# A change to a kernel

A Trainium2 kernel in raw Bass. Each change is traced through the code before it is run; then its result is given, and at the end why.

## The inputs

From the reference program:

~~~python
D_MODEL = 1024
BATCH = 1
SEQ = 128
DEPTH = 2
DEC_BATCH = 1
DEC_SEQ = 512
PAST_LEN = 128
GRID_W = 64
HEAD_DIM = 64
N_RET_HEADS = 8
N_NA_HEADS = 8
RET_WIDTH = N_RET_HEADS * HEAD_DIM
NA_WIDTH = N_NA_HEADS * HEAD_DIM
MIX_WIDTH = RET_WIDTH + NA_WIDTH
IN_WIDTH = 4 * RET_WIDTH + 3 * NA_WIDTH
D_FF = 2816
CONV_W = 3
CHUNK = 128
NA_KH_MAX = 8
NA_KW = 16
NA_QB = 16
NA_KB = 2 * NA_KW
ATTN_QBLOCK = 128
ROPE_BASE = 10000.0
EPS = 1e-6
NEG_INF = -1e9
kernel_name = "hymba_retention_natten_prefix_dit"
_drawn_inputs = setup_inputs
def setup_inputs(seed: int = 0) -> dict:
    key = jax.random.key(seed)
    ks = jax.random.split(key, 24)
    f32 = jnp.float32
    def nrm(k, shape, scale):
        return scale * jax.random.normal(k, shape, f32)
    decay_base = jnp.log(jnp.power(2.0, 5.0 + jnp.arange(N_RET_HEADS, dtype=f32)) - 1.0)
    return {
        'x_prompt': nrm(ks[0], (BATCH, SEQ, D_MODEL), 1.0),
        'x_sample': nrm(ks[1], (DEC_BATCH, DEC_SEQ, D_MODEL), 1.0),
        'c': nrm(ks[2], (DEC_BATCH, D_MODEL), 1.0),
        'cache_na_k': nrm(ks[3], (DEC_BATCH, DEPTH, PAST_LEN, N_NA_HEADS, HEAD_DIM), 1.0),
        'cache_na_v': nrm(ks[4], (DEC_BATCH, DEPTH, PAST_LEN, N_NA_HEADS, HEAD_DIM), 1.0),
        'state_ret_fwd': nrm(ks[5], (DEC_BATCH, DEPTH, N_RET_HEADS, HEAD_DIM, HEAD_DIM), 0.5),
        'state_ret_bwd': nrm(ks[6], (DEC_BATCH, DEPTH, N_RET_HEADS, HEAD_DIM, HEAD_DIM), 0.5),
        'c_ctx': nrm(ks[7], (D_MODEL,), 1.0),
        'ada_w': nrm(ks[8], (DEPTH, D_MODEL, 6 * D_MODEL), 0.5 * D_MODEL ** -0.5),
        'ada_b': nrm(ks[9], (DEPTH, 6 * D_MODEL), 0.02),
        'g_pre_mix': 1.0 + nrm(ks[10], (DEPTH, D_MODEL), 0.05),
        'g_post_mix': 1.0 + nrm(ks[11], (DEPTH, D_MODEL), 0.05),
        'g_pre_ffn': 1.0 + nrm(ks[12], (DEPTH, D_MODEL), 0.05),
        'g_post_ffn': 1.0 + nrm(ks[13], (DEPTH, D_MODEL), 0.05),
        'w_in': nrm(ks[14], (DEPTH, D_MODEL, IN_WIDTH), D_MODEL ** -0.5),
        'ret_decay_fwd': decay_base + nrm(ks[15], (DEPTH, N_RET_HEADS), 0.1),
        'ret_decay_bwd': decay_base + nrm(ks[16], (DEPTH, N_RET_HEADS), 0.1),
        'na_rpb': nrm(ks[17], (DEPTH, N_NA_HEADS, 2 * NA_KH_MAX - 1, 2 * NA_KW - 1), 0.5),
        'w_out': nrm(ks[18], (DEPTH, MIX_WIDTH, D_MODEL), MIX_WIDTH ** -0.5),
        'w_up': nrm(ks[19], (DEPTH, D_MODEL, 2 * D_FF), D_MODEL ** -0.5),
        'conv_w': nrm(ks[20], (DEPTH, CONV_W, 2 * D_FF), CONV_W ** -0.5),
        'conv_b': nrm(ks[21], (DEPTH, 2 * D_FF), 0.02),
        'w_down': nrm(ks[22], (DEPTH, D_FF, D_MODEL), D_FF ** -0.5),
    }
def setup_inputs(seed=0):
    import zlib
    import numpy as np
    out = dict(_drawn_inputs(seed))
    spreads = {}
    factors = {'state_ret_fwd': 8.0, 'state_ret_bwd': 8.0, 'conv_b': 5.187}
    for name, (base, spread) in spreads.items():
        noise = np.random.default_rng([zlib.crc32(name.encode()), seed]).standard_normal(out[name].shape)
        drawn = base * np.exp(spread * noise) if base else spread * noise
        out[name] = jnp.asarray(drawn.astype(out[name].dtype))
    for name, factor in factors.items():
        out[name] = (out[name] * factor).astype(out[name].dtype)
    return out
~~~

## The kernel

This version passes the check below. Parts that the changes do not touch are left out, as marked.

~~~python
from contextlib import ExitStack
import numpy as np
import concourse.bass as bass
from concourse import mybir
F32 = mybir.dt.float32
F32R = mybir.dt.float32r
ACT = mybir.ActivationFunctionType
ALU = mybir.AluOpType
AX = mybir.AxisListType
P = 128
D = 1024
DEPTH = 2
# ... lines 13 to 15 left out
NT = TOK // P
TH = 2 * P
GAP = 2
TZ = TOK + 2 * GAP
MZ = TOK + GAP
HZ = TZ // 2
# ... lines 22 to 26 left out
H = 8
# ... lines 28 to 31 left out
W = 512
NB_IN = 7
W_IN_COL = [0, 1, 2, 3, 6, 5, 4]
B_TOK = 5
# ... lines 36 to 38 left out
SCALE = DH ** -0.5
# ... lines 40 to 94 left out
PAIRS = [(g, i) for g in range(GROUPS) for i in range(NQB)]
# ... lines 96 to 118 left out
def build(nc, t):
    with ExitStack() as ctx:
# ... lines 121 to 135 left out
        with ExitStack() as s:
            gb_ffn = sb("gb_ffn", [P, 2, W], F32, s)
# ... lines 138 to 158 left out
        rstd = sb("rstd", [P, NT])
# ... lines 160 to 166 left out
        with ExitStack() as s:
            mz = sb("mz", [P, 2, 2, MZ], F32R, s)
            ada_junk = sb("ada_junk", [P, D], F32, s)
# ... lines 170 to 197 left out
        with ExitStack() as s:
            xn = sb("xn", [P, 2, D], F32, s)
            zt = sb("zt", [P, W], F32, s)
            sq = sb("sq", [P, D], F32, s)
            with ExitStack() as s2:
                tf = sb("tf", [P, 2, KD, P], F32, s2)
                lead = sb("lead", [P, KD, 1024], F32, s2)
                xl = sb("xl", [P, NT, D], F32, s2)
                cond_row = sb("cond_row", [1, 2 * D], F32, s2)
                ones = sb("ones", [1, P], F32, s2)
                cond_T = sb("cond_T", [P, KD, 2], F32, s2)
            with ExitStack() as s2:
                s_sum = sb("s_sum", [P, 3, HP, HZ], F32, s2)
            y_mix = sb("y_mix", [P, NT, W], F32, s)
            gb_mix = sb("gb_mix", [P, 2, D], F32, s)
# ... lines 213 to 230 left out
        bank = [ctx.enter_context(nc.psum_tensor(f"bank{i}", [P, 512], F32)) for i in range(8)]
        PER, PRIME, LEAD = {}, {}, {}
        def counted(name, per, prime=0, lead=0):
            s_ = sem(name)
            PER[s_], PRIME[s_], LEAD[s_] = per, prime, lead
            return s_
# ... lines 237 to 247 left out
        y_out = sem("y_out")
# ... lines 249 to 268 left out
        norm_mod = counted("norm_mod", 2 * NT)
        norm_mod2 = counted("norm_mod2", 2 * NT)
# ... lines 271 to 315 left out
        gates_in = counted("gates_in", 16 * 5)
        y_done = counted("y_done", 4 * (NT - 1))
        y_sq = counted("y_sq", 4 * NT)
        y_copied = counted("y_copied", 2 * NT)
        y_base = counted("y_base", 2)
# ... lines 321 to 326 stand in the diff
        conv_done = counted("conv_done", G_UP, 4)
        silu_done = counted("silu_done", KF)
        m_done = counted("m_done", KF, 2)
        mhi_done = counted("mhi_done", KF + KT_KEPT)
# ... lines 331 to 337 stand in the diff
        t2_done = counted("t2_done", NSP)
        t3_done = counted("t3_done", NSP)
        t4_done = counted("t4_done", NSP)
        blk_hi = counted("blk_hi", PROD * NSP)
        blk_lo = counted("blk_lo", 5 * NSP)
# ... lines 343 to 348 left out
        gates = nc.dram_tensor("gates", [DEPTH, 2, 2, D], F32, kind="Internal").ap()
        na_v = nc.dram_tensor("na_v", [DEPTH, TOK, W], F32, kind="Internal").ap()
        block = ctx.enter_context(nc.Block())
        def at(s_, layer, n):
            return layer * PER[s_] + (n + PRIME[s_] + LEAD[s_])
# ... lines 354 to 364 left out
        IN_BANKS = [(0, 4, 1, 5, 2), (3, 6, 0, 4, 1), (5, 2, 3, 6, 0), (5, 4, 6, 7, 0), (5, 4, 6, 7, 0)]
        DOWN_BANKS = IN_BANKS[0]
# ... lines 367 to 371 left out
        MIX_TILES = (1, 2, 3, 4, 0)
        MIX_BANKS = [6, 7, 7, 7, 7]
        KQ_BANKS = [(4, 5), (6, 7), (0, 1), (2, 3), (4, 5), (0, 1), (2, 3), (6, 7)]
        NA_S = [(0, 1), (2, 3)]
# ... lines 376 to 381 left out
        out_bank = [[0, 1, 2, 3, 4], [5, 6, 7, 4, 5]]
# ... lines 383 to 406 left out
        def h_part(r, k):
            return h_all[:, HP * k:HP * (k + 1), HZ * r:HZ * (r + 1)]
# ... lines 409 to 415 left out
        def _(sp_):
            def column(h, i):
                before = LEAD_COLS[0][i]
                if h and before in LEAD_PE:
                    sp_.wait_ge(lead_pe, LEAD_PE.index(before) + 1)
                elif h:
                    sp_.wait_ge(ada_part, LEAD_DVE.index(before) + 1)
                    sp_.wait_ge(lead_dve, LEAD_DVE.index(before) + 1)
                sp_.dma_start(lead[:, i, :], t["lead"][KD * h + i]).then_inc(lead_full[i], 16)
            def weight(g):
                sp_.wait_ge(raw_free[g], 1)
                sp_.dma_start(raw[:, g, :], t["stream"][g, 0:1, :, :].rearrange("o p n -> p (o n)")).then_inc(raw_full[g], 16)
            def tokens(tt):
                src = t["xs"][(tt - 1) * P:tt * P, :] if tt else t["xp"]
                sp_.dma_start(x[:, tt, :], src).then_inc(x_in[tt], 16)
            def stream(layer, first, last):
                with sp_.Fori(first, last) as r:
                    rnd = sp_.snap(r + layer * ROUNDS) if layer else r
                    for s in range(SLOTS):
                        src = t["stream"][s, bass.ds(rnd, 1), :, :].rearrange("o p n -> p (o n)")
                        sp_.wait_ge(raw_free[s], rnd + 1)
                        sp_.dma_start(raw[:, s, :], src).then_inc(raw_full[s], 16)
            sp_.dma_start(cond_row[:], t["cond"]).then_inc(cond_in, 16)
            sp_.dma_start(cond_T[:], t["cond_T"]).then_inc(cond_T_in, 16)
# ... lines 440 to 442 left out
            sp_.dma_start(ident[:], t["ident"]).then_inc(ident_in, 16)
            for i in range(4, KD):
                column(0, i)
            sp_.wait_ge(primed, 1)
            tokens(1)
            weight(0)
            sp_.dma_start(par[:], t["par"]).then_inc(gains_in, 16)
# ... lines 450 to 461 left out
            for dst, src in [(rope[:], t["rope"]), (dist[:], t["dist"]), (qpos[:], t["qpos"]),
                             (kpos[:], t["kpos"]), (masks[:], t["masks"])]:
                sp_.dma_start(dst, src).then_inc(const_in, 16)
            for layer in range(DEPTH):
                lay = slice(layer, layer + 1)
                for dst, src in [(dec[:, 0, :], t["dec_f"][lay].to_broadcast([P, H])),
                                 (dec[:, 1, :], t["dec_b"][lay].to_broadcast([P, H])),
                                 (st0[:], t["st0"][lay].rearrange("o p n -> p (o n)")),
                                 (ctx_kT[:], t["ctx_kT"][lay].rearrange("o p n -> p (o n)")),
                                 (ctx_v[:, :, 0:DH], t["ctx_v"][lay].rearrange("o p h d -> (o p) h d"))]:
# ... lines 472 to 481 stand in the diff
        @block.gpsimd
        def _(pool):
            for n, (s_, k) in enumerate((s_, k) for s_, k in PRIME.items() if k):
                pool.memset(prime[:, n:n + 1], 0.0).then_inc(s_, k)
            pool.memset(ones[:], 1.0).then_inc(ones_done, 1)
# ... lines 487 to 489 left out
            def exponents(dst, d):
                return pool.tensor_tensor(
                    dst, dist[:, d, :].unsqueeze(1).unsqueeze(1).to_broadcast([P, 2, HP, P]),
                    lg[:, d, :].rearrange("p (i e) -> p e i", e=2).unsqueeze(3).to_broadcast([P, 2, HP, P]), ALU.mult)
            for layer in range(DEPTH):
                def decayed(dst, tt, d):
                    return pool.tensor_tensor(dst, tm[:, tt, :].rearrange("p (h d) -> p h d", h=H),
                                              kdec[:, d, :].unsqueeze(2).to_broadcast([P, H, DH]), ALU.mult)
# ... lines 498 to 503 left out
                for dst, tt in ((kdc[:], 0), (kdf[:, 0], 2), (kdf[:, 1], 3)):
                    decayed(dst, tt, 0).then_inc(kd_done, 1)
# ... lines 506 to 508 left out
                pool.tensor_tensor(dtab[:], dtab[:], pr[:, 0], ALU.add).then_inc(dt_lin, 1)
# ... lines 510 to 514 left out
                pool.tensor_tensor(dtab[:], dtab[:], ident[:].unsqueeze(1).unsqueeze(1).to_broadcast([P, 2, HP, P]),
                                   ALU.add).then_inc(dt_done, 1)
                for a in range(HP):
                    pool.wait_ge(bias_in[a], at(bias_in[a], layer, 16))
                    for h in (2 * a, 2 * a + 1):
                        for c0, n, m0 in VARIANTS:
                            part = bias[:, h, c0:c0 + n * CG * ROWS].rearrange("p (g r c) -> p g r c", g=n, c=CG)
                            i_ = pool.tensor_tensor(
                                part, part,
                                masks[:, m0 * CG:(m0 + n) * CG].rearrange("p (g c) -> p g c", c=CG).unsqueeze(2)
                                .to_broadcast([P, n, ROWS, CG]), ALU.add)
                    i_.then_inc(bias_done, 1)
                def first_sum(i, e):
# ... lines 528 to 530 left out
                    pool.tensor_tensor(g_, g_, a_, ALU.subtract).then_inc(t1_done, 1)
                def second_sum(i, e):
                    pool.wait_ge(t1_done, at(t1_done, layer, nth(i, e) + 1))
                    pool.tensor_tensor(spare(e), raw[:, 2 * e + 1, W:2 * W], raw[:, 2 * e + 1, 0:W],
                                       ALU.subtract).then_inc(t2_done, 1)
                def third_sum(i, e):
# ... lines 537 to 539 left out
                    pool.tensor_tensor(a_, spare(e), a_, ALU.subtract).then_inc(t3_done, 1)
                def fourth_sum(i, e):
                    pool.wait_ge(t3_done, at(t3_done, layer, nth(i, e) + 1))
                    pool.tensor_tensor(spare(e), spare(e), raw[:, 2 * e, W:2 * W], ALU.subtract).then_inc(t4_done, 1)
                def gated(q, e):
                    pool.wait_ge(silu_done, at(silu_done, layer, q + 1))
                    t_ = m[:, bass.ds(q, 1), :]
                    pool.tensor_tensor(t_, t_, cvg[:, e:e + 1, :], ALU.mult).then_inc(m_done, 1)
                pool.wait_ge(mix_lo, at(mix_lo, layer, NT + GROUPS))
                pool.memset(h_all[:, :, P:P + GAP], 0.0)
                pool.memset(h_all[:, :, MZ:TZ], 0.0).then_inc(pad_done, 1)
                pool.wait_ge(raw_free[3], at(raw_free[3], layer, S_UP0 // 4 + 1))
                first_sum(1, 0)
# ... lines 553 to 561 stand in the diff
                gated(0, 0)
                third_sum(1, 1)
                fourth_sum(1, 1)
                with pool.Fori(1, NSP // 2) as i:
                    for e in range(2):
                        pool.wait_ge(c_sum, at(c_sum, layer, 5 * nth(i, e) + 5))
# ... lines 568 to 578 left out
        def half_done(w, n, tt, layer):
            if tt < NT - 1:
                return y_done, at(y_done, layer, (NT - 1) * (2 * w + n) + tt + 1)
            last = W_DOWN0 + G_HALF * (n + 1) if w else W_OUT0 + 4 * (n + 1)
            return w_used, at(w_used, layer, last)
# ... lines 584 to 587 left out
        def x_ready(w, tt, layer):
            return at(x_done, layer, NT * w + tt + 1 - NT)
# ... lines 590 to 613 left out
        def _(act):
# ... lines 615 to 625 left out
            def row_squares(w, tt, layer):
                i = NT * w + tt
                act.wait_ge(x_done, x_ready(w, tt, layer))
                act.activation(sq[:], x[:, tt, :], ACT.Square, accum_out=ssq[:, 0, tt:tt + 1]).then_inc(pre_sq, 1)
                act.wait_ge(pre_sq, at(pre_sq, layer, i + 1))
                act.activation(std[:, tt:tt + 1], ssq[:, 0, tt:tt + 1], ACT.Sqrt, bias=eps[:],
                               scale=1.0 / D).then_inc(pre_std, 1)
            def scaled(w, tt, layer):
# ... lines 634 to 637 left out
                act.activation(xn[:, i % 2, :], x[:, tt, :], ACT.Copy, scale=rstd[:, tt:tt + 1]).then_inc(norm_x, 1)
            def modulate(w, tt, layer):
# ... lines 640 to 651 left out
                i_.then_inc(norm_mod2, 1)
            def high(w, tt, layer):
                i = NT * w + tt
                act.wait_ge(norm_mod, at(norm_mod, layer, i + 1))
                act.wait_ge(norm_mod2, at(norm_mod2, layer, i + 1))
# ... lines 657 to 675 left out
            def qk_evac(b, tts, layer):
                dst, scale = (kT, 1.0) if b else (qT, SCALE)
                if layer and tts[0] == 0:
                    act.wait_ge(kv_out, at(kv_out, layer - 1, 48))
                for tt in tts:
                    act.wait_ge(qk_tp, at(qk_tp, layer, NT * qk_blocks.index(b) + tt + 1))
                    act.activation(dst[:, :, tt * P:(tt + 1) * P], blk(bank[qk_bank(b, tt)][:]), ACT.Copy,
# ... lines 683 to 711 left out
            def kq_evac(b, a, layer):
                j = HP * (b - B_TOK) + a
                lo, hi = (bank[i] for i in KQ_BANKS[j])
                dst, scale = (kT, 1.0) if b == B_TOK else (qT, SCALE)
# ... lines 716 to 719 left out
                act.activation(dst[:, a, 0:P], lo[:, 0:P], ACT.Copy, scale=scale)
                for r0, r1, src in ((0, 2, lo[:, P + GAP:TH + GAP]), (2, ROWS, hi[:, 0:TOK - TH])):
                    if b == B_TOK:
                        out = dst[:, a, P:TOK].rearrange("p (g r c) -> p g r c", g=NG, c=CG)[:, :, r0:r1, :]
# ... lines 724 to 728 left out
            def tile_squares(w, n, tt, layer):
                b = DOWN_BANKS[tt] if w else out_bank[n][tt]
                i = 2 * NT * w + NT * n + tt
                act.wait_ge(*half_done(w, n, tt, layer))
                act.activation((sq_ffn if w else sq)[:, 0:W], bank[b][:], ACT.Square,
                               accum_out=ssq[:, n, tt:tt + 1]).then_inc(y_sq, 1)
                act.wait_ge(y_sq, at(y_sq, layer, i + 1))
                if n == 1:
                    act.wait_ge(y_base, at(y_base, layer, w + 1))
                    act.activation(std[:, tt:tt + 1], ssq[:, 1, tt:tt + 1], ACT.Sqrt, bias=base[:, tt:tt + 1],
                                   scale=1.0 / D).then_inc(post_std, 1)
# ... lines 740 to 840 left out
            def lead_scaled(tt):
                act.wait_ge(pre_rstd, tt + 1)
                act.activation(xl[:, tt, :], x[:, tt, :], ACT.Copy, scale=rstd[:, tt:tt + 1]).then_inc(norm_x, 1)
            def lead_modulate(h, tt):
# ... lines 845 to 853 left out
                i_.then_inc(norm_mod2, 1)
            def lead_high(h, tt):
                if (h, tt) in MOD_ACT:
                    act.wait_ge(norm_mod2, MOD_ACT.index((h, tt)) + 1)
                else:
                    act.wait_ge(norm_mod, MOD_DVE.index((h, tt)) + 1)
# ... lines 860 to 888 left out
            for layer in range(DEPTH):
                for b in range(NB_IN):
# ... lines 891 to 930 left out
                    for tt in range(NT):
# ... lines 932 to 936 left out
                        src = bank[in_bank(b, tt)][:]
                        if b == 3:
                            act.activation(sg[:, tt, :], src, ACT.Silu).then_inc(in_copied, 1)
                            continue
                        dst = vt[:, tt].rearrange("p h d -> p (h d)") if b == 2 else vn[:, tt, :]
                        act.activation(dst, src, ACT.Copy).then_inc(in_copied, 1)
# ... lines 943 to 951 left out
                def exponentials(i, e):
# ... lines 953 to 955 left out
                    src, scale = (bank[NA_S[i % 2][e]][:, 0:P], 1.0) if g == HP else (sp[:, i % 2, e, 0:n], -1.0)
                    act.activation(sp[:, i % 2, e, 0:n], src, ACT.Exp, bias=nmax[:, i % 2, e:e + 1], scale=scale,
# ... lines 958 to 964 left out
                for i in range(NPU + 3):
# ... lines 966 to 979 left out
                    if i >= 6 and i % 4 == 2:
                        g = (i - 6) // 4
                        act.wait_ge(na_n, at(na_n, layer, g + 1))
                        src = nao[:, g % 2, :]
                        if g == HP:
                            act.activation(aT_hi[:, HP:KD, 0:P], blk(src), ACT.Copy).then_inc(mix_hi, 1)
                        else:
                            act.activation(query_order(aT_hi[:, HP + g, P + GAP:MZ]),
                                           src.rearrange("p (j r c) -> p j r c", j=NQB, c=CB), ACT.Copy).then_inc(mix_hi, 1)
                act.wait_ge(mix_lo, at(mix_lo, layer, NT + GROUPS))
                load_gates(0, gb_mix, layer)
# ... lines 991 to 1000 left out
                def load_ffn_gates(n):
                    for c in range(2):
                        act.dma_start(gb_ffn[:, c, :], gates[layer:layer + 1, 1, c, n * W:(n + 1) * W].to_broadcast([P, W])
# ... lines 1004 to 1007 left out
                def column_mid(i, e, g):
# ... lines 1009 to 1018 left out
                    if g:
                        act.wait_ge(m_done, at(m_done, layer, q - 1))
                    bias_ = par[:, bass.ds(q + (layer * NPAR + C_CB + g * KF), 1)]
                    act.activation(column_out(g, e, q, 0, n0), bank[lo][:, 0:n0], ACT.Identity, bias=bias_, scale=tap(1, g, q, layer))
                    act.activation(column_out(g, e, q, n0, MZ), bank[hi][:, 0:MZ - n0], ACT.Identity, bias=bias_,
# ... lines 1024 to 1030 stand in the diff
                def block_high(n, i, e, first=False):
                    if n in (0, 4):
                        act.wait_ge(*pair_full(2 * e, i, layer))
                    elif n == 6:
                        act.wait_ge(*pair_full(2 * e + 1, i, layer))
                    else:
# ... lines 1037 to 1047 left out
                def down_high(n, kt, dst):
                    act.wait_ge(m_done, at(m_done, layer, kt + 1))
                    act.activation(dst, m[:, kt, :], ACT.Copy).then_inc(mhi_done, 1)
# ... lines 1051 to 1128 left out
                if layer + 1 < DEPTH:
# ... lines 1130 to 1133 left out
        def _(dve):
            def split_lo(g, layer):
                s, n = stream_of(g), width(g)
                dve.wait_ge(hi_done, at(hi_done, layer, g + 1))
                dve.tensor_tensor(w_lo[:, g % 4, 0:n], raw[:, s % 4, 0:n], w_hi[:, g % 4, 0:n].bitcast(F32),
                                  ALU.subtract).then_inc(raw_free[s % 4], 1)
            def ada_start(col, layer):
                return 0.0 if col < ADA_FIRST else par[:, layer * NPAR + C_AB + col:layer * NPAR + C_AB + col + 1]
            def ada_first(col, layer):
# ... lines 1143 to 1146 left out
                dve.tensor_tensor_reduce((ada_junk if col < ADA_FIRST else ada_sq)[:], raw[:, s % 4, :], cond[:, 0, :], 1.0, ada_start(col, layer), ALU.mult,
                                         ALU.add, mod[:, col, 0:1]).then_inc(ada_part, 1)
            def ada_second(col, layer):
                slot = stream_ada(col) % 4
                src = raw[:, slot, :]
                dve.tensor_tensor_reduce(src, src, cond[:, 1, :], 1.0, ada_start(col, layer), ALU.mult, ALU.add,
# ... lines 1153 to 1156 left out
            def times_gain(f0, c0, plus, layer):
                c0 += layer * NPAR
                return dve.scalar_tensor_tensor(mod[:, f0:f0 + KD, :], mod[:, f0:f0 + KD, :], plus,
                                                par[:, c0:c0 + KD].unsqueeze(2).to_broadcast([P, KD, 2]),
                                                ALU.add, ALU.mult)
            def row_scale(w, tt, layer):
                i = NT * w + tt
                dve.wait_ge(pre_std, at(pre_std, layer, i + 1))
                dve.reciprocal(rstd[:, tt:tt + 1], std[:, tt:tt + 1]).then_inc(pre_rstd, 1)
            def modulate(w, tt, layer):
# ... lines 1167 to 1169 left out
                for k in range(KV):
                    sc, sh = gain(k, w, 1 if tt else 0)
                    src = bank[tp_banks(w, tt)[k // HP]][:, k % HP * P:(k % HP + 1) * P]
                    i_ = dve.tensor_scalar(h_all[:, k, toks(tt)] if w else tf[:, i % 2, k, :], src, sc, sh, ALU.mult, ALU.add)
                i_.then_inc(norm_mod, 1)
            def low(w, tt, layer):
                i = NT * w + tt
                dve.wait_ge(norm_hi, at(norm_hi, layer, i + 1))
                if w:
                    dve.tensor_tensor(aT_lo[:, :, toks_gap(tt)], h_all[:, :, toks_gap(tt)], aT_hi[:, :, toks_gap(tt)].bitcast(F32),
                                      ALU.subtract).then_inc(norm_lo, 1)
# ... lines 1181 to 1183 left out
                dve.tensor_tensor(aT_lo[:, :, toks(tt)], tf[:, i % 2], aT_hi[:, :, toks(tt)].bitcast(F32),
                                  ALU.subtract).then_inc(norm_lo, 1)
            def mod_pre(layer):
# ... lines 1187 to 1189 left out
                dve.tensor_tensor(mod[:, 0:ADA_FIRST, :], mod[:, 0:ADA_FIRST, :],
                                  par[:, p + C_AB:p + C_AB + ADA_FIRST].unsqueeze(2).to_broadcast([P, ADA_FIRST, 2]),
                                  ALU.add).then_inc(mod_done, 1)
                dve.wait_ge(mod_done, at(mod_done, layer, 1))
                times_gain(KD, C_GM, 1.0, layer).then_inc(mod_done, 1)
            def decays(layer):
# ... lines 1196 to 1201 left out
                dve.tensor_scalar(T[0], T[2], 2.0, None, ALU.add).then_inc(lg_step, 1)
# ... lines 1203 to 1207 left out
                dve.tensor_tensor(T[1], T[2], T[0], ALU.mult).then_inc(lg_step, 1)
                n += 1
                after()
                dve.tensor_tensor(T[0], T[1], T[1], ALU.mult).then_inc(lg_step, 1)
                n += 1
                after()
                dve.tensor_scalar(T[3], T[0], 1.0 / 15, None, ALU.mult).then_inc(lg_step, 1)
                n += 1
                for c in (13, 11, 9, 7, 5, 3):
                    after()
                    dve.scalar_tensor_tensor(T[3], T[3], 1.0 / c, T[0], ALU.add, ALU.mult).then_inc(lg_step, 1)
                    n += 1
                after()
                dve.scalar_tensor_tensor(T[3], T[3], 1.0, T[1], ALU.add, ALU.mult).then_inc(lg_step, 1)
# ... lines 1222 to 1225 left out
                dve.scalar_tensor_tensor(lg[:].rearrange("p a h -> p (a h)"), T[3], -2.0, T[2], ALU.mult,
                                         ALU.add).then_inc(lg_step, 1)
# ... lines 1228 to 1234 left out
            def rotate(b, tts, layer):
                for tt in tts:
# ... lines 1237 to 1244 left out
                    src = ps_[:].rearrange("p (h g e f) -> p h g e f", h=H, g=2, e=2)
# ... lines 1246 to 1249 left out
                    dve.tensor_tensor(t1[:, 0, :].rearrange("p (h d) -> p h d", h=H),
                                      ps_[:].rearrange("p (h d) -> p h d", h=H),
                                      rope[:, 0, tt - 1, :].unsqueeze(1).to_broadcast([P, H, DH]),
                                      ALU.mult).then_inc(rope_part, 1)
                    for e_ in range(2):
                        dve.tensor_tensor(swp[:, :, :, e_, :], src[:, :, :, 1 - e_, :],
                                          sin[:, :, e_, :].unsqueeze(1).to_broadcast([P, H, 2, 16]),
                                          ALU.mult).then_inc(rope_part, 1)
                    dve.wait_ge(rope_part, at(rope_part, layer, n + 3))
                    dve.tensor_tensor(tm[:, tt, :], t1[:, 0, :], t1[:, 1, :], ALU.add).then_inc(rope_done, 1)
            def decay_queries(c, layer):
# ... lines 1261 to 1265 left out
                for e in range(2):
                    for d in range(2):
                        q_, x_ = slice(DH * e, DH * (e + 1)), slice(DH * d, DH * (d + 1))
                        i_ = dve.tensor_tensor(qf[x_, c % 2, :, e, :], qT[q_, :, P + P * c:2 * P + P * c], qexp[q_, :, d, :],
                                               ALU.mult)
                i_.then_inc(qf_done, 1)
            def chunk_state(s, layer):
# ... lines 1273 to 1277 left out
                for rows, old, new in parts:
                    src = st0[rows] if s == 1 else sst[rows, old]
                    i_ = dve.tensor_tensor(sst[rows, new], src, cdec[rows].unsqueeze(2).to_broadcast([DH, H, DH]), ALU.mult)
# ... lines 1281 to 1283 left out
                for rows, old, new in parts:
                    i_ = dve.tensor_tensor(sst[rows, new], bank[INC_BANKS[s - 1]][rows, :].rearrange("p (h e) -> p h e", h=H),
                                           sst[rows, new], ALU.add)
                i_.then_inc(sst_done, 1)
            def weigh_scores(c, layer):
                for e in range(2):
# ... lines 1290 to 1294 left out
                    dve.tensor_tensor(pr[:, c % 2, e], blk(bank[RET_BANKS[e]][:]), dtab[:, e],
                                      ALU.mult).then_inc(ret_p, 1)
# ... lines 1297 to 1324 left out
            def centre(i, layer):
# ... lines 1326 to 1328 left out
                dve.tensor_reduce(gn[:, 0, tt, :], o, AX.X, ALU.add).then_inc(gn_sum, 1)
                dve.wait_ge(gn_sum, at(gn_sum, layer, 2 * i + 1))
                dve.tensor_scalar(gn[:, 1, tt, :], gn[:, 0, tt, :], -1.0 / DH, None, ALU.mult).then_inc(gn_sum, 1)
                dve.wait_ge(gn_sum, at(gn_sum, layer, 2 * i + 2))
                dve.tensor_tensor(vt[:, tt], o, gn[:, 1, tt, :].unsqueeze(2).to_broadcast([P, H, DH]),
                                  ALU.add).then_inc(gn_read, 1)
            def mix_low(ns, layer):
                for n in ns:
                    dve.wait_ge(mix_hi, at(mix_hi, layer, n + 1))
                    dst = (slice(None), slice(0, HP), toks(MIX_TILES[n]))
                    dve.tensor_tensor(aT_lo[dst], blk(bank[MIX_BANKS[n]][:]), aT_hi[dst].bitcast(F32),
                                      ALU.subtract).then_inc(mix_lo, 1)
            def na_weigh(i, layer):
# ... lines 1342 to 1347 left out
                for e in range(2):
                    src, n = bank[NA_S[i % 2][e]], width_of(PAIRS[i])
                    if g == HP:
                        dve.tensor_reduce(nmax[:, i % 2, e:e + 1], src[:, 0:P], AX.X, ALU.max,
                                          negate=True).then_inc(na_m, 1)
                    else:
                        c0 = keys_of(jb)[0]
                        dve.tensor_tensor_reduce(sp[:, i % 2, e, 0:n], src[:, 0:n], bias[:, 2 * g + e, c0:c0 + n],
                                                 -1.0, BIG, ALU.add, ALU.min, nmax[:, i % 2, e:e + 1]).then_inc(na_m, 1)
            def group_sums(layer):
                for i in range(NT):
                    tt = (i + 1) % NT
                    dve.wait_ge(gn_sq, at(gn_sq, layer, i + 1))
                    dve.tensor_reduce(gn[:, 2, tt, :], tm[:, tt, :].rearrange("p (h d) -> p h d", h=H), AX.X,
                                      ALU.add).then_inc(gn_step, 1)
            def group_norm(layer):
                for i in range(NT):
# ... lines 1365 to 1370 left out
                    dve.tensor_tensor(x3, x3, gn[:, 3, tt, :].unsqueeze(2).to_broadcast([P, H, DH]),
                                      ALU.mult).then_inc(gn_step, 1)
                    dve.wait_ge(gn_step, at(gn_step, layer, n + 2))
                    dve.tensor_tensor(sg[:, tt, :], vt[:, tt].rearrange("p h d -> p (h d)"), sg[:, tt, :], ALU.mult).then_inc(ret_done, 1)
            def post_tile(w, tt, layer):
                y = y_ffn if w else y_mix
# ... lines 1377 to 1394 stand in the diff
                def root(tt):
                    row_scale(1, tt, layer)
                def mod_(tt):
                    modulate(1, tt, layer)
                post_tile(0, 0, layer)
# ... lines 1400 to 1421 left out
                dve.wait_ge(norm_mod, at(norm_mod, layer, 2 * NT))
                dve.wait_ge(norm_mod2, at(norm_mod2, layer, 2 * NT))
                dve.tensor_tensor(s_sum[:, 0], h_part(1, 0), h_part(1, 1), ALU.add).then_inc(s_sum_done, 1)
# ... lines 1425 to 1460 left out
            def first_half(w, layer):
                y, gb = (y_ffn, gb_ffn) if w else (y_mix, gb_mix)
                dve.wait_ge(gates_in, at(gates_in, layer, 48 if w else 16))
                for tt in range(NT):
                    dve.wait_ge(y_sq, at(y_sq, layer, 2 * NT * w + tt + 1))
                    dve.tensor_tensor(y[:, tt, :], bank[DOWN_BANKS[tt] if w else tt][:], gb[:, 1 if tt else 0, 0:W], ALU.mult).then_inc(y_copied, 1)
                dve.wait_ge(y_sq, at(y_sq, layer, 2 * NT * w + NT))
                dve.tensor_scalar(base[:], ssq[:, 0, :], 1.0 / D, EPS, ALU.mult, ALU.add).then_inc(y_base, 1)
            dve.wait_ge(primed, 1)
            def lead_products(n):
# ... lines 1471 to 1477 left out
                dve.tensor_tensor_reduce(ada_sq[:], lead[:, i, :], cond[:, 0, :], 1.0, 0.0, ALU.mult, ALU.add,
                                         mod[:, col, 0:1]).then_inc(ada_part, 1)
                dve.wait_ge(cond_silu, 5)
                dve.tensor_tensor_reduce(lead[:, i, :], lead[:, i, :], cond[:, 1, :], 1.0, 0.0, ALU.mult, ALU.add,
                                         mod[:, col, 1:2]).then_inc(lead_dve, 1)
            def lead_mod(h):
# ... lines 1484 to 1494 left out
                dve.tensor_tensor(mod[:, mine, :], mod[:, mine, :], bias(mine), ALU.add).then_inc(mod_done, 1)
                dve.tensor_tensor(mod[:, sc, :], mod[:, sc, :], bias(sc), ALU.add).then_inc(mod_done, 1)
                dve.wait_ge(mod_done, 4 * h + 2)
                dve.scalar_tensor_tensor(mod[:, sc, :], mod[:, sc, :], 1.0,
                                         par[:, C_GM + ks.start:C_GM + ks.stop].unsqueeze(2).to_broadcast([P, HALF_K, 2]),
                                         ALU.add, ALU.mult).then_inc(mod_done, 1)
                dve.wait_ge(lead_pe, LEAD_PE.index(pe_done[-1]) + 1)
                n = LEAD_PE.index(pe_done[0])
                dve.tensor_tensor(mod[:, theirs, :], bank[LEAD_ADA][:, 2 * n:2 * (n + len(pe_done))].rearrange("p (n c) -> p n c", c=2),
                                  bias(theirs), ALU.add).then_inc(mod_done, 1)
            def lead_modulate(h, tt):
                dve.wait_ge(norm_tp, NT * h + tt + 1)
                dve.wait_ge(mod_done, 4 * h + 4)
                for a in range(HALF_K):
                    k = HALF_K * h + a
                    sc, sh = gain(k, 0, 1 if tt else 0)
                    i_ = dve.tensor_scalar(tf[:, tt % 2, k, :], bank[LEAD_TP[(NT * h + tt) % 2]][:, a * P:(a + 1) * P],
                                           sc, sh, ALU.mult, ALU.add)
                i_.then_inc(norm_mod, 1)
            def lead_low(h, tt):
                ks = slice(HALF_K * h, HALF_K * (h + 1))
                dve.wait_ge(norm_hi, NT * h + tt + 1)
                dve.tensor_tensor(aT_lo[:, ks, toks(tt)], tf[:, tt % 2, ks, :], aT_hi[:, ks, toks(tt)].bitcast(F32),
                                  ALU.subtract).then_inc(norm_lo, 1)
# ... lines 1519 to 1556 left out
            for layer in range(DEPTH):
                dve.wait_ge(par_in, at(par_in, layer, 80))
                lg_in = dec[:].rearrange("p a h -> p (a h)")
                dve.tensor_scalar(lgt[:, 0, :], lg_in, -1.0, None, ALU.mult).then_inc(lg_step, 1)
# ... lines 1561 to 1597 left out
                for i in range(NPU + 3):
# ... lines 1599 to 1616 left out
                    if i >= 6 and i % 4 == 2:
                        g = (i - 6) // 4
                        dve.wait_ge(mix_tp, at(mix_tp, layer, NT + g + 1))
                        dve.tensor_tensor(nao[:, g % 2, :], nao[:, g % 2, :], bank[NA_O[g % 2]][:], ALU.mult).then_inc(na_n, 1)
                    if i >= 7 and i % 4 == 3 or i == NPU + 2:
                        g = HP if i == NPU + 2 else (i - 7) // 4
                        dve.wait_ge(mix_hi, at(mix_hi, layer, NT + g + 1))
                        src = nao[:, g % 2, :]
                        if g == HP:
                            dve.tensor_tensor(aT_lo[:, HP:KD, 0:P], blk(src), aT_hi[:, HP:KD, 0:P].bitcast(F32),
                                              ALU.subtract).then_inc(mix_lo, 1)
                        else:
                            dve.tensor_tensor(query_order(aT_lo[:, HP + g, P + GAP:MZ]),
                                              src.rearrange("p (j r c) -> p j r c", j=NQB, c=CB),
                                              query_order(aT_hi[:, HP + g, P + GAP:MZ].bitcast(F32)),
                                              ALU.subtract).then_inc(mix_lo, 1)
# ... lines 1633 to 1641 left out
                def column_conv(i, e, g):
# ... lines 1643 to 1645 left out
                    for ps_, n, c0 in ((bank[lo], n0, 1), (bank[hi], MZ - n0 - 1, n0 + 1)):
                        t_ = column_out(g, e, q, c0, c0 + n)
                        dve.scalar_tensor_tensor(t_, ps_[:, 0:n], tap(0, g, q, layer), t_, ALU.mult, ALU.add).then_inc(tap_left, 1)
                    dve.wait_ge(tap_left, at(tap_left, layer, 4 * q + 2 * g + 1))
                    t_ = column_out(g, e, q, 0, n0 - 1)
                    dve.scalar_tensor_tensor(t_, bank[lo][:, 1:n0], tap(2, g, q, layer), t_, ALU.mult, ALU.add)
                    dve.wait_ge(tap_left, at(tap_left, layer, 4 * q + 2 * g + 2))
                    t_ = column_out(g, e, q, n0 - 1, MZ - 1)
                    dve.scalar_tensor_tensor(t_, bank[hi][:, 0:MZ - n0], tap(2, g, q, layer), t_, ALU.mult,
                                             ALU.add).then_inc(conv_done, 1)
                def s_low(n):
                    dst = (s31_lo[:, 1], s2_hl[:, 1], s31_lo[:, 0], aT_lo[:, 0:HP, HZ:TZ])[n]
                    hi = (s31_hi[:, 1], s2_hl[:, 0], s31_hi[:, 0], aT_hi[:, 0:HP, HZ:TZ])[n]
                    dve.wait_ge(s_hi_done, at(s_hi_done, layer, n + 1))
                    dve.tensor_tensor(dst, s_sum[:, n % 3], hi.bitcast(F32), ALU.subtract).then_inc(s_lo_done, 1)
                def block_low(n, i, e):
                    dve.wait_ge(blk_hi, at(blk_hi, layer, PROD * nth(i, e) + n + 1))
                    i_ = dve.tensor_tensor(block_of(w_lo, n), block_source(n, e), block_of(w_hi, n).bitcast(F32), ALU.subtract)
# ... lines 1664 to 1669 left out
                def first_with_sixth(i, e):
                    dve.wait_ge(u1_done, at(u1_done, layer, nth(i, e) + 1))
                    dve.wait_ge(blk_mm, at(blk_mm, layer, PROD * nth(i, e) + 2))
                    dve.tensor_tensor(u2[:], bank[UP_BANKS[e][1]][:, 0:HZ], u1[:], ALU.add).then_inc(c_sum, 1)
                def with_seventh(i, e):
                    dve.wait_ge(blk_mm, at(blk_mm, layer, PROD * nth(i, e) + 3))
                    dve.wait_ge(c_sum, at(c_sum, layer, 5 * nth(i, e) + 1))
                    dve.tensor_tensor(u3[:], bank[UP_BANKS[e][2]][:, 0:HZ], u2[:], ALU.add).then_inc(c_sum, 1)
                def gate_late(i, e):
                    dve.wait_ge(blk_mm, at(blk_mm, layer, PROD * nth(i, e) + 4))
                    dve.wait_ge(c_sum, at(c_sum, layer, 5 * nth(i, e) + 2))
                    dve.tensor_tensor(bank[UP_BANKS[e][2]][:, 0:HZ], bank[UP_BANKS[e][3]][:, 0:HZ], u3[:], ALU.add).then_inc(c_sum, 1)
                def gate_sum(i, e):
                    dve.wait_ge(c_sum, at(c_sum, layer, 5 * nth(i, e) + 3))
                    dve.tensor_tensor(u2[:], bank[UP_BANKS[e][3]][:, 0:HZ], u2[:], ALU.add).then_inc(u4_done, 1)
                def value_early(i, e):
                    dve.wait_ge(blk_mm, at(blk_mm, layer, PROD * nth(i, e) + 5))
                    a_ = bank[UP_BANKS[e][0]][:, 0:HZ]
                    dve.tensor_tensor(a_, a_, u1[:], ALU.add).then_inc(c11_done, 1)
                def value_late(i, e):
                    dve.wait_ge(blk_mm, at(blk_mm, layer, PROD * nth(i, e) + 6))
                    b_ = bank[UP_BANKS[e][1]][:, 0:HZ]
                    dve.tensor_tensor(b_, u3[:], b_, ALU.subtract).then_inc(c_sum, 1)
                def gate_early(i, e):
                    dve.wait_ge(blk_mm, at(blk_mm, layer, PROD * nth(i, e) + 7))
                    d_ = bank[UP_BANKS[e][3]][:, 0:HZ]
                    dve.wait_ge(u4_done, at(u4_done, layer, nth(i, e) + 1))
                    dve.tensor_tensor(d_, d_, u2[:], ALU.add).then_inc(c_sum, 1)
                def down_low(n, kt, dst, hi):
                    dve.wait_ge(mhi_done, at(mhi_done, layer, KF * n + kt + 1))
# ... lines 1700 to 1706 stand in the diff
                block_low(1, 1, 0)
                column_conv(None, 0, 1)
                s_low(2)
                block_low(2, 1, 0)
                s_low(0)
# ... lines 1712 to 1787 left out
                if layer + 1 < DEPTH:
# ... lines 1789 to 1793 left out
        def _(pe):
# ... lines 1795 to 1798 left out
            def norm_transposes(w, tt, layer):
                i = NT * w + tt
                pe.wait_ge(norm_x, at(norm_x, layer, i + 1))
                for half, b in enumerate(tp_banks(w, tt)):
                    if w == 0:
                        if tt + half >= 2:
                            pe.wait_ge(norm_mod, at(norm_mod, layer, i - 1 + half))
                            pe.wait_ge(norm_mod2, at(norm_mod2, layer, i - 1 + half))
                    elif tt < 2:
                        pe.wait_ge(y_copied, at(y_copied, layer, 2 * tt + half + 1))
                        pe.wait_ge(y_sq, at(y_sq, layer, 2 * tt + half + 1))
                    elif tt == 2:
                        pe.wait_ge(x_done, at(x_done, layer, 3))
                    elif tt == 3:
                        pe.wait_ge(norm_mod, at(norm_mod, layer, NT + 3))
                        pe.wait_ge(norm_mod2, at(norm_mod2, layer, NT + 3))
# ... lines 1815 to 2098 left out
            def second_half(tt, qs, layer):
                tok = toks(tt)
                if tt == 3 and qs[0] == 0:
                    pe.wait_ge(y_copied, at(y_copied, layer, NT))
                    pe.wait_ge(y_sq, at(y_sq, layer, NT))
# ... lines 2104 to 2434 left out
~~~

## The check

Each version is built for the chip and then run in the instruction-level simulator with its race detector on. The run must end, and the outputs must be finite and agree with the reference within bounds. A version can fail by a data race, a semaphore race, a deadlock, NaN or inf, wrong values, a read of memory that it has not written, or a refusal by the build. The simulator fills memory that was never written with NaN and refuses most reads of bytes that still belong to an earlier tile.

## Change 1, to the kernel above

~~~diff
--- before.py
+++ after.py
@@ -321,6 +321,7 @@
         post_std = counted("post_std", 2 * NT)
         post_rstd = counted("post_rstd", 2 * NT)
         post_y = counted("post_y", 2 * NT)
+        x_half = counted("x_half", 2 * NT)
         x_done = counted("x_done", 2 * NT, 2 * NT)
         tap_mid = counted("tap_mid", G_UP)
         tap_left = counted("tap_left", 2 * G_UP)
@@ -331,7 +332,8 @@
         mlo_done = counted("mlo_done", KF + KT_KEPT)
         gap_done = counted("gap_done", 1)
         pad_done = counted("pad_done", 1)
-        s_sum_done = counted("s_sum_done", 4)
+        s_sum_done = counted("s_sum_done", 3)
+        s3_done = counted("s3_done", 1)
         s_hi_done = counted("s_hi_done", 4)
         s_lo_done = counted("s_lo_done", 4)
         t1_done = counted("t1_done", NSP)
@@ -472,10 +474,12 @@
                     sp_.dma_start(dst, src).then_inc(par_in, 16)
                 stream(layer, 0 if layer else 1, ROUNDS)
             for tt in range(NT):
-                sp_.wait_ge(x_done, DEPTH * 2 * NT + NT + tt + 1)
                 dst = t["yp"] if tt == 0 else t["ys"][(tt - 1) * P:tt * P, :]
-                sp_.dma_start(dst, x[:, tt, :]).then_inc(y_out, 16)
-            sp_.wait_ge(y_out, 16 * NT)
+                sp_.wait_ge(x_half, at(x_half, DEPTH - 1, NT + tt + 1))
+                sp_.dma_start(dst[:, 0:W], x[:, tt, 0:W]).then_inc(y_out, 16)
+                sp_.wait_ge(x_done, at(x_done, DEPTH - 1, NT + tt + 1))
+                sp_.dma_start(dst[:, W:D], x[:, tt, W:D]).then_inc(y_out, 16)
+            sp_.wait_ge(y_out, 16 * 2 * NT)
             sp_.wait_ge(kv_out, 16 * 3 * DEPTH)
         MOD_PRE, MOD_ALL = 2, 5
         LG_ABS, LG_ALL = 2, 20
@@ -553,9 +557,12 @@
                 second_sum(1, 0)
                 first_sum(1, 1)
                 second_sum(1, 1)
+                pool.wait_ge(norm_mod, at(norm_mod, layer, 2 * NT))
+                pool.wait_ge(norm_mod2, at(norm_mod2, layer, 2 * NT))
+                pool.tensor_tensor(s_sum[:, 2], h_part(0, 0), h_part(1, 0), ALU.subtract).then_inc(s3_done, 1)
                 third_sum(1, 0)
                 fourth_sum(1, 0)
-                pool.wait_ge(s_sum_done, at(s_sum_done, layer, 3))
+                pool.wait_ge(s_sum_done, at(s_sum_done, layer, 2))
                 pool.wait_ge(s_lo_done, at(s_lo_done, layer, 3))
                 pool.wait_ge(blk_lo, at(blk_lo, layer, 5))
                 pool.tensor_tensor(s_sum[:, 0], h_part(0, 1), s_sum[:, 1], ALU.subtract).then_inc(s_sum_done, 1)
@@ -1024,7 +1031,10 @@
                                    scale=tap(1, g, q, layer)).then_inc(tap_mid, 1)
                 def s_high(n):
                     dst = (s31_hi[:, 1], s2_hl[:, 0], s31_hi[:, 0], aT_hi[:, 0:HP, HZ:TZ])[n]
-                    act.wait_ge(s_sum_done, at(s_sum_done, layer, n + 1))
+                    if n == 2:
+                        act.wait_ge(s3_done, at(s3_done, layer, 1))
+                    else:
+                        act.wait_ge(s_sum_done, at(s_sum_done, layer, 3 if n == 3 else n + 1))
                     if n == 3:
                         act.wait_ge(w_used, at(w_used, layer, W_UP0 + G_ONE))
                     act.activation(dst, s_sum[:, n % 3], ACT.Copy).then_inc(s_hi_done, 1)
@@ -1377,18 +1387,19 @@
                 if w and tt == 0:
                     dve.wait_ge(gates_in, at(gates_in, layer, 80))
                 c, i = (0 if tt == 0 else 1), NT * w + tt
+                src = bank[DOWN_BANKS[tt] if w else out_bank[1][tt]][:]
+                if tt:
+                    dve.wait_ge(x_done, at(x_done, layer, i))
+                dve.wait_ge(*half_done(w, 1, tt, layer))
+                dve.tensor_tensor(zt[:], src, gb_ffn[:, c, :] if w else gb_mix[:, c, W:D], ALU.mult).then_inc(post_y, 1)
                 dve.wait_ge(post_std, at(post_std, layer, i + 1))
                 dve.reciprocal(rstd[:, tt:tt + 1], std[:, tt:tt + 1]).then_inc(post_rstd, 1)
                 dve.wait_ge(post_rstd, at(post_rstd, layer, i + 1))
-                if tt:
-                    dve.wait_ge(x_done, at(x_done, layer, i))
-                src = bank[DOWN_BANKS[tt] if w else out_bank[1][tt]][:]
                 dve.scalar_tensor_tensor(x[:, tt, 0:W], y[:, tt, :], rstd[:, tt:tt + 1], x[:, tt, 0:W],
-                                         ALU.mult, ALU.add)
-                dve.scalar_tensor_tensor(zt[:], src, rstd[:, tt:tt + 1], gb_ffn[:, c, :] if w else gb_mix[:, c, W:D],
-                                         ALU.mult, ALU.mult).then_inc(post_y, 1)
+                                         ALU.mult, ALU.add).then_inc(x_half, 1)
                 dve.wait_ge(post_y, at(post_y, layer, i + 1))
-                dve.tensor_tensor(x[:, tt, W:D], x[:, tt, W:D], zt[:], ALU.add).then_inc(x_done, 1)
+                dve.scalar_tensor_tensor(x[:, tt, W:D], zt[:], rstd[:, tt:tt + 1], x[:, tt, W:D],
+                                         ALU.mult, ALU.add).then_inc(x_done, 1)
             def turn_ffn(layer):
                 def weight(c):
                     split_lo(W_UP0 + c, layer)
@@ -1700,7 +1711,6 @@
                     dve.tensor_tensor(dst, m[:, kt, :], hi.bitcast(F32), ALU.subtract).then_inc(mlo_done, 1)
                 dve.wait_ge(s_sum_done, at(s_sum_done, layer, 1))
                 dve.tensor_tensor(s_sum[:, 1], s_sum[:, 0], h_part(0, 0), ALU.subtract).then_inc(s_sum_done, 1)
-                dve.tensor_tensor(s_sum[:, 2], h_part(0, 0), h_part(1, 0), ALU.subtract).then_inc(s_sum_done, 1)
                 s_low(1)
                 column_conv(None, 0, 0)
                 block_low(0, 1, 0)
~~~

### Trace

1. Hunks in order.
 a. New semaphore `x_half`, 2·NT per layer.
 b. `s_sum_done` per layer 4 → 3; new `s3_done`, 1 per layer.
 c. SP stores `x[:, tt]` in two halves, behind `x_half` and `x_done`; `y_out` total 16·2·NT.
 d. Pool gains `s_sum[:, 2] = h_part(0,0) − h_part(1,0)` behind `norm_mod`, `norm_mod2`, incrementing `s3_done`; its `s_sum_done` wait goes 3 → 2.
 e. ACT `s_high(n)`: n == 2 waits on `s3_done`, n == 3 on `s_sum_done` 3.
 f. DVE `post_tile`: the read of PSUM `src` into `zt` moves ahead of the `post_std` wait, behind `half_done(w, 1, tt, layer)`; `rstd` is applied in the last instruction; `x_half` is incremented.
 g. DVE loses the `s_sum[:, 2]` instruction.

2. Constants. The bank tuples hold five entries and `MIX_TILES` five tiles, so NT = 5. `x_done` has per 10, prime 10; `y_done` per 16; `y_sq` per 20; `post_std` per 10.

3. Hunk c, counts. The old wait was 20 + 5 + tt + 1 = 26 + tt. The new `at(x_done, 1, 6 + tt)` = 10 + 6 + tt + 10 = 26 + tt, the same. `at(x_half, 1, 6 + tt)` = 16 + tt: `post_tile` increments once per call, ten calls per layer, so layer 1, w = 1, tile tt brings it to 10 + 5 + tt + 1. Only DVE increments it. Ten DMAs of 16 give 160 = 16·2·5. Does the first DMA overlap the later write? It reads `x[:, tt, 0:W]`, the last instruction writes `x[:, tt, W:D]`: disjoint columns. Closed.

4. `x_done` still sits on the last instruction of `post_tile`, after the 0:W write on the same queue; the Trainium skill, "PSUM — Partial Sum Buffer", gives the VectorE queue as strict FIFO. Consumers of `x` see the same arrangement as before.

5. Hunks b, d, e, g, counts of `s_sum_done`. Per layer: DVE `s_sum[:, 0]` → 1, DVE `s_sum[:, 1]` → 2, Pool's rewrite of `s_sum[:, 0]` → 3. That matches per 3. Pool waits for 2 before its increment, so value 2 can only come from DVE's second instruction. `s_high`: n = 0 waits 1, n = 1 waits 2, n = 3 waits 3; in layer 1 these are 4, 5, 6. No wait can be met by two different increments.

6. Pool's new instruction. Operands `s_sum` and `h_all` are SBUF, and Pool already writes both, so the memory is legal. Shapes are [P, HP, HZ] throughout. `h_part(0,0)` covers columns 0:HZ, which contain the pad P:P+GAP; `h_part(1,0)` covers HZ:TZ, which contain MZ:TZ. Who writes them first? The tokens come from `modulate` (waits on `norm_mod`, `norm_mod2` at 10, the same pair DVE uses before `s_sum[:, 0]`). The pads come from Pool's own memsets. No printed Pool line waits on `pad_done` directly. A chain may exist: `second_sum` waits `t1_done`, incremented by the later Pool instruction `first_sum`, on the same partitions per core. This is a possible race only, left open on what the detector credits.

7. Is `s_sum[:, 2]` free when Pool writes it? `s_sum` reuses the scope of `tf`, `lead`, `xl`, used with w = 0, earlier than `norm_mod` at 10. Readers: `s_high(2)` waits `s3_done`; `s_low(2)` waits `s_hi_done` 3, which follows it. The order of the `s_high` calls is in lines left out. No cycle shows: Pool's new waits are on the norm stage, which needs nothing later from Pool in the printed lines.

8. Hunk f, what the old order gave. The old read of `src` came after `dve.wait_ge(post_std, at(post_std, layer, i + 1))`. ACT increments `post_std` in `tile_squares` with n == 1, after `act.activation(..., bank[b][:], ACT.Square, ...).then_inc(y_sq, 1)` and `act.wait_ge(y_sq, ...)`. So ACT's read of `bank[b]` had finished before DVE read it.

9. Hunk f, the new order. For n = 1, ACT reads b = `DOWN_BANKS[tt] if w else out_bank[1][tt]`; DVE's `src` is the same expression. Both read all 512 columns on all 128 partitions. ACT waits `half_done(w, 1, tt, layer)`; DVE now waits the same value.
 - Layer 0, w = 0, tt = 0: bank 5; both wait `y_done` ≥ 4·1 + 0 + 1 = 5. DVE has no `x_done` wait at tt = 0.
 - tt = 2: bank 7; `y_done` ≥ 7; DVE also `x_done` ≥ 2 + 10 = 12.
 - tt = 4: bank 5; both wait `w_used` at `W_OUT0 + 8`.
 - w = 1, tt = 0: bank 0; `y_done` ≥ 4·3 + 1 = 13, plus `gates_in` 80.

10. Does any other wait order DVE's read after ACT's? `x_done` at i is incremented by tile tt − 1, which waited `post_std` for tile tt − 1 only. `first_half` waits `y_sq` up to 2·NT·w + NT = 5, the n = 0 squares; the n = 1 square of tile 0 makes `y_sq` 6. `gates_in` counts DMAs. `turn_ffn` calls `post_tile(0, 0, layer)` with no wait printed before it; the lines between `first_half` and `turn_ffn` are left out. The reverse order is absent too: ACT waits on nothing that DVE's `zt` instruction increments before its Square. The same "PSUM" page states that ScalarE and VectorE on one bank and quadrant collide, read against read included, with wrong data for the readers. Both engines are released by one PE increment, so the two reads of bank 5 are unordered on every schedule. `first_half` shows the guard the kernel uses for this case: `dve.wait_ge(y_sq, ...)` before reading the bank. The new read has none. This is a PSUM bank conflict.

11. Remaining places in f. `zt` reuse: for tt > 0 the `x_done` wait covers the previous tile's read of `zt`; for tt = 0 the previous reader lies a whole phase back. `post_y` still orders the write of `zt` before its read. `gb_mix[:, c, W:D]` and `gb_ffn`: the gate waits stay ahead in DVE's stream; for w = 0 `first_half` waits `gates_in` 16 while two rows are loaded, and the further wait, if any, is in lines left out. Values: (src·gb)·rstd + x equals the former (src·rstd)·gb + x up to rounding. One PSUM input per instruction, fp32, is legal. PE's reuse of the bank behind `x_done` 3 still follows both reads, since `x_done` follows `post_std`.

12. Weighing. Counts, shapes and values close. The unordered ACT and DVE reads of one bank (steps 9, 10) are certain and come first, at layer 0, w = 0, tt = 0 on bank 5. The pad read on Pool (step 6) is only possible and comes later. The forecast is a data race reported as a PSUM bank conflict.

Verdict before the run: it fails with a data race (chance of passing: 10 in 100).

### Result

The version failed with a data race.

~~~text
PsumBankConflict: PSUM bank conflict (core 0): Activation READ(bank5) and the earlier DVE READ(bank5) both use PSUM bank 5, partitions 0-31, and nothing orders them: the earlier instruction is DVE instruction #485 and engine Activation is only synchronized with DVE instructions through #478.
Prior Instruction I-3876 : DVE TensorTensor wait:S[y_done]>=5 out=[dt.float32@zt_set:[[512, 128], [1, 512]]] in=[dt.float32@bank5_set:[[512, 128], [1, 512]], dt.float32@gb_mix_set+512:[[2048, 128], [1, 512]]] op=AluOpType.mult  update:S[post_y]++1
Current Instruction I-1171 : ACT Activation wait:S[y_done]>=5 out=[dt.float32@sq_set:[[1024, 128], [1, 512]], dt.float32@ssq_set+5:[[10, 128], [1, 1]]] in=[dt.float32@bank5_set:[[512, 128], [1, 512]], 0, 1, 0] func=ActivationFunctionType.Square  update:S[y_sq]++1
~~~

## Trying a fix

Step 10 found this fault. The message's DVE #485 (I-3876) is `post_tile`'s `zt` product and I-1171 is ACT's n = 1 Square; both wait only `y_done` >= 5 and read bank 5. The product needs ACT's `y_sq` increment for its tile, 6 here, on every call.

~~~diff
--- before.py
+++ after.py
@@ -1392,4 +1392,5 @@
                     dve.wait_ge(x_done, at(x_done, layer, i))
                 dve.wait_ge(*half_done(w, 1, tt, layer))
+                dve.wait_ge(y_sq, at(y_sq, layer, 2 * NT * w + NT + tt + 1))
                 dve.tensor_tensor(zt[:], src, gb_ffn[:, c, :] if w else gb_mix[:, c, W:D], ALU.mult).then_inc(post_y, 1)
                 dve.wait_ge(post_std, at(post_std, layer, i + 1))
~~~

The wait asks for the increment of exactly the Square that reads `src`: counts 6 to 10 for w = 0 and 16 to 20 for w = 1, within 20 per layer. ACT raises it before `post_std`, which DVE awaits anyway, so no cycle is added. Later uses of the bank behind `post_y` follow both reads. The remaining risk is a hidden fault in Pool's new subtraction, its pad read or an aliased buffer, which looks small. Chance of passing: 88 in 100.

The patched version passed the check.

The run confirms the cause: with the `y_sq` wait the conflict is gone and no other report appears, though no chip ran the patched version. The patch cures the fault and gives up only the overlap of ACT's Square with DVE's product; the product still starts ahead of the `post_std` wait. The `half_done` wait kept before it is now redundant, since the Square waits for the same value. `first_half` already has its guard.

## Why change 1 failed

Rule, from the Trainium skill, "PSUM — Partial Sum Buffer": ScalarE and VectorE must not access one bank and quadrant at once, read against read included.

Before the change, `dve.wait_ge(post_std, ...)` stood ahead of DVE's read and so kept it behind ACT's Square of the same bank.

A chip would be harmed when the two reads overlap, which is likely as one increment releases both: the page gives status 1004 and wrong data for colliding readers (not run).

The trace in hindsight. Steps 8 to 10 hold and decided it.

Step 10 rested on left-out DVE lines holding no further wait; the message confirms that nothing orders the pair. Step 7 (`s_sum` reusing earlier space, order of the `s_high` calls) and step 11 (the gate rows behind `gates_in` 16) also rested on left-out lines.

The second suspicion, Pool's read of the pads in step 6, stands unchanged in the patched version, so the checker does not object to it; that settles nothing about the chip (not run).

To carry over. When an engine's access to a PSUM bank, read or write, is moved above a wait, check whether that wait also ordered it after another engine's access to the same bank and quadrant. Waiting on the same matmul semaphore value as the other reader orders both after the matmul, not against each other.
